# A change to a kernel

A Trainium2 kernel in raw Bass. Each change is traced through the code before it is run; then its result is given, and at the end why.

## The inputs

From the reference program:

~~~python
D_MODEL = 1024
BATCH = 1
SEQ = 512
DEPTH = 2
CHUNK = 64
N_MIXERS = 4
GROUP_WIDTH = D_MODEL // N_MIXERS
MIX_WIDTH = N_MIXERS * GROUP_WIDTH
GM_HEADS = 4
GM_HEAD_DIM = GROUP_WIDTH // GM_HEADS
GM_BLOCK = 128
MLA_HEADS = 4
MLA_NOPE_DIM = 64
MLA_ROPE_DIM = 32
MLA_QK_DIM = MLA_NOPE_DIM + MLA_ROPE_DIM
MLA_V_DIM = GROUP_WIDTH // MLA_HEADS
MLA_Q_RANK = 192
MLA_KV_RANK = 128
ROPE_THETA = 10000.0
ATTN_BLOCK = 128
S5_GROUP = 16
S5_GROUPS = GROUP_WIDTH // S5_GROUP
S5_STATE = 64
S5_DT_MIN = 1e-3
S5_DT_MAX = 1e-1
HG_HEADS = 4
HG_DK = GROUP_WIDTH // HG_HEADS
HG_DV = GROUP_WIDTH // HG_HEADS
D_FF = 2816
CONV_W = 3
DN_ALPHA = (2 * DEPTH) ** 0.25
DN_BETA = (8 * DEPTH) ** -0.25
ADA_SCALE = 0.25
IN_SIZES = (GROUP_WIDTH, GROUP_WIDTH, MLA_Q_RANK, MLA_KV_RANK, MLA_ROPE_DIM,
            GROUP_WIDTH, GROUP_WIDTH, GROUP_WIDTH, GROUP_WIDTH, GROUP_WIDTH)
IN_COLS = sum(IN_SIZES)
IN_SPLITS = tuple(sum(IN_SIZES[:i + 1]) for i in range(len(IN_SIZES) - 1))
~~~

The reference program's inputs, by name, type and shape:

~~~text
x: float32 [1, 512, 1024]
c: float32 [1, 1024]
ln_in_g: float32 [1024]
ln_in_b: float32 [1024]
hg_lb_logits: float32 [2, 256]
w_ada: float32 [2, 1024, 6144]
b_ada: float32 [2, 6144]
w_in: float32 [2, 1024, 2144]
gm_ln_g: float32 [2, 256]
gm_ln_b: float32 [2, 256]
gm_ws: float32 [2, 4, 128, 128]
gm_bs: float32 [2, 4, 128]
mla_q_norm: float32 [2, 192]
mla_kv_norm: float32 [2, 128]
mla_w_uq: float32 [2, 192, 384]
mla_w_ukv: float32 [2, 128, 512]
s5_a_re: float32 [2, 16, 64]
s5_a_im: float32 [2, 16, 64]
s5_b_re: float32 [2, 16, 64, 16]
s5_b_im: float32 [2, 16, 64, 16]
s5_c_re: float32 [2, 16, 16, 64]
s5_c_im: float32 [2, 16, 16, 64]
s5_d: float32 [2, 256]
s5_log_step: float32 [2, 16]
s5_w_glu: float32 [2, 256, 256]
s5_b_glu: float32 [2, 256]
hg_norm_g: float32 [2, 256]
merge_g: float32 [2, 1024]
w_out: float32 [2, 1024, 1024]
ln1_g: float32 [2, 1024]
ln1_b: float32 [2, 1024]
w_up: float32 [2, 1024, 5632]
conv_w: float32 [2, 3, 5632]
conv_b: float32 [2, 5632]
w_down: float32 [2, 2816, 1024]
ln2_g: float32 [2, 1024]
ln2_b: float32 [2, 1024]
~~~

## The kernel

This version passes the check below. Parts that the changes do not touch are left out, as marked.

~~~python
from contextlib import ExitStack
import concourse.bass as bass
from concourse import mybir
F32 = mybir.dt.float32
F32R = mybir.dt.float32r
I32 = mybir.dt.int32
ALU = mybir.AluOpType
ACT = mybir.ActivationFunctionType
AX_X = mybir.AxisListType.X
P = 128
D = 1024
T = 512
L = 2
KD = D // P
NB = T // P
CHUNK = 64
NCH = T // CHUNK
GW = 256
CT = GW // P
QR = 192
QH = QR // 2
ROPE = 32
NOPE = 64
QK = NOPE + ROPE
HEADS = 4
HD = 64
ST = 8
DFF = 2816
KF = DFF // P
NP2 = KF // 2
ALPHA = (2 * L) ** 0.25
SCALE = float(QK) ** -0.5
LEVELS = [32, 16, 8, 4, 2, 1]
NEG = -1.0e30
MAGIC = 12582912.0
TWO_PI = 6.283185
(U0, U1, F0, F1, Q0, Q1, I0, I1, G0, G1, CKV, CQ0, CQ1, AV0, AV1, AU0, AU1) = range(17)
NPROJ = 17
ORDER = [("win", j) for j in range(NPROJ)] + [("out", m) for m in range(KD)] + \
    [("up", m) for m in range(2 * KF)] + [("down", k) for k in range(KF)]
POS = {c: n for n, c in enumerate(ORDER)}
RING = 4
AHEAD = RING - 1
SLOT = KD * P
NCHUNK = len(ORDER)
NVIRT = -(-NCHUNK // RING) * RING
SLOT_TOTAL = [len(range(s, NCHUNK, RING)) for s in range(RING)]
FIRST_OUT, FIRST_UP, FIRST_DOWN = POS[("out", 0)], POS[("up", 0)], POS[("down", 0)]
NSPLIT = NCHUNK - FIRST_OUT
SCRATCH = 24064
MOD_L = 48
MOD_PRE = MOD_BODY = L * MOD_L // (L + 1)
MOD_EARLY = 8
ARING = 2
assert MOD_PRE * (L + 1) == L * MOD_L and MOD_PRE % ARING == 0
DOWN_DONE = [KD - 1] + list(range(KD - 1))
def mods_after(j):
    if j < MOD_EARLY // 2:
        return range(2 * j, 2 * j + 2)
    if 6 <= j < 6 + ST:
        return range(MOD_EARLY + 3 * (j - 6), MOD_EARLY + 3 * (j - 5))
    return range(0)
PA = [("b_ada", 48), ("gm_g", GW), ("gm_b", GW), ("gm_ws", HEADS * P), ("gm_bs", CT * P),
      ("q_norm", 2), ("kv_norm", 1), ("w_uq", 2 * HEADS * QK), ("w_uqs", 2 * HEADS * ROPE), ("w_ukv", 2 * GW),
      ("s5_are", CT * 64), ("s5_aim", CT * 64), ("s5_ls", CT * 64), ("s5_bre", CT * 64), ("s5_bim", CT * 64),
      ("s5_cre", ST * 16), ("s5_cim", ST * 16), ("s5_sre", ST), ("s5_sim", ST), ("s5_sls", ST),
      ("s5_d", CT), ("w_glu", CT * GW), ("b_glu", CT), ("hg_lb", CT * L), ("hg_sel", CT * L), ("hg_g", CT),
      ("merge", KD), ("ln1_g", KD), ("ln1_b", KD)]
PB = [("conv_w", 3 * 2 * KF), ("conv_b", 2 * KF), ("ln2_g", KD), ("ln2_b", KD), ("ln2_a", 1)]
CF = [("rope_c", T), ("rope_s", T), ("iota", T), ("reset", T), ("ident", P), ("ones", P), ("head", 2), ("nhead", 2),
      ("pair", 2), ("half_pi", 1), ("mask_q", P), ("mask_k", P), ("levels", 7 * P), ("lng", KD), ("lnb", KD)]
def offsets(pack):
    at, o = {}, 0
    for name, n in pack:
        at[name] = (o, n)
        o += n
    return at, o
PA_AT, PA_N = offsets(PA)
PB_AT, PB_N = offsets(PB)
CF_AT, CF_N = offsets(CF)
def trunk(nc, x, consts, c_row, par_a, par_b, w_ada, w_in, w_out, w_up, w_down, out):
    ctx = ExitStack()
    with ctx:
        def sb(name, shape, dt=F32):
            return ctx.enter_context(nc.sbuf_tensor(name, shape, dt))
        banks = [ctx.enter_context(nc.psum_tensor(f"bank{i}", [P, T], F32)) for i in range(8)]
        def twins(name, shape):
            with nc.sbuf_tensor(name, shape, F32) as plain:
                pass
            return plain, sb(name + "_r", shape, F32R)
        xa = sb("xa", [P, KD, T])
        hm, hm_r = twins("hm", [P, KD, T])
        ym, ym_r = twins("ym", [P, KD, T])
        ring, ring_r = twins("ring", [P, RING, SLOT])
        ada = sb("ada", [P, ARING, D])
        silu_c = sb("silu_c", [P, D])
        mods = sb("mods", [P, L * MOD_L])
# ... lines 98 to 100 left out
        mod = sb("mod", [P, 40])
        s1c = sb("s1c", [P, KD])
        s2c = sb("s2c", [P, KD])
        g1p = sb("g1p", [P, KD])
        g2p = sb("g2p", [P, KD])
        ga = sb("ga", [P, 2, KD])
        st = sb("st", [P, 64])
        small = sb("small", [P, 96])
        scr, scr_r = twins("scr", [P, SCRATCH])
        idle = sb("idle", [P, 128])
        taken = [0]
        def carve(n, at=None):
            a = taken[0] if at is None else at
            if at is None:
                taken[0] += n
            assert a + n <= SCRATCH, a + n
            return scr[:, a:a + n]
        def tiles(ap, n, w=T):
            return ap.rearrange("p (n w) -> p n w", w=w)
# ... lines 120 to 158 left out
        hf = tiles(carve(KF * T, 0), KF)
        cv0 = wh0 + RING * SLOT
        cv = tiles(carve(6 * T, cv0), 6)
        hs0 = cv0 + 6 * T
        hs = tiles(scr_r[:, hs0:hs0 + 4 * T], 4)
        assert hs0 + 4 * T <= taken[0] - 2 * T and taken[0] == SCRATCH
        def sems(*names):
            return {n: ctx.enter_context(nc.semaphore(n)) for n in names}
        ada_in = [ctx.enter_context(nc.semaphore(f"ada_in{i}")) for i in range(ARING)]
        landed = [ctx.enter_context(nc.semaphore(f"landed{i}")) for i in range(RING)]
        S = {
            **sems("const_in", "para_in", "parb_in", "x_in", "chunk_used", "c_in", "layer_done", "mixers_done", "out_done"),
            **sems("dve_chain", "act_chain", "pool_chain"),
# ... lines 172 to 174 left out
            **sems("s5_ang", "s5_trig", "s5_par", "s5_turn", "s5_tab", "s5_b", "s5_pin", "s5_bp", "s5_pout", "s5_h", "s5_c",
                   "s5_y", "s5_gelu", "s5_glu", "s5_gate", "s5_done"),
# ... lines 177 to 185 left out
        def p_a(name, a=0, n=None):
            o, w = PA_AT[name]
            return pa[:, o + a:o + (w if n is None else a + n)]
        def p_b(name, a=0, n=None):
            o, w = PB_AT[name]
            return pb[:, o + a:o + (w if n is None else a + n)]
        def c_f(name, a=0, n=None):
            o, w = CF_AT[name]
            return cf[:, o + a:o + (w if n is None else a + n)]
        ident = c_f("ident")
        ones = c_f("ones")
# ... lines 197 to 200 left out
        def idle_col():
            carried[0] += 1
            return idle[:, carried[0] - 1:carried[0]]
        def wait_apart(eng, s, value):
            eng.wait_ge(s, value)
            carry[eng]()
        class Chain:
            def __init__(self, eng, s, per_layer):
                self.eng, self.s, self.per, self.l, self.n, self.base = eng, s, per_layer, 0, 0, 0
            def post(self, ins):
                self.n += 1
                ins.then_inc(self.s, 1)
                return ins
            def settle(self):
                self.eng.wait_ge(self.s, self.l * self.per + (self.base + self.n))
            def settle_apart(self):
                wait_apart(self.eng, self.s, self.l * self.per + (self.base + self.n))
            def link(self, ins):
                self.post(ins)
                self.settle()
            def layer(self, l):
                self.base, self.n, self.l = self.base + self.n, 0, l
            def close(self, ins):
                assert self.per > self.n, self.n
                ins.then_inc(self.s, self.per - self.n)
        @block.sync
        def _(sp):
            sp.dma_start(silu_c[:, :], c_row).then_inc(S["c_in"], 16)
            sp.dma_start(cf[:, :], consts).then_inc(S["const_in"], 16)
            sp.dma_start(xa[:, :, :], x).then_inc(S["x_in"], 16)
            for i in range(MOD_PRE):
                if i >= ARING:
                    sp.wait_ge(S["ada_used"], i - ARING + 1)
                sp.dma_start(ada[:, i % ARING, :], w_ada[0, i]).then_inc(ada_in[i % ARING], 16)
            with sp.Fori(0, L) as l:
                sp.wait_ge(S["mixers_done"], l + 1)
                sp.dma_start(pa[:, :], par_a[l]).then_inc(S["para_in"], 16)
                def load(n):
                    kind, j = ORDER[n]
                    sp.wait_ge(S["chunk_used"], l * NVIRT + (n + 1))
                    src = {"win": w_in, "out": w_out, "up": w_up, "down": w_down}[kind]
                    sp.dma_start(ring[:, n % RING, :], src[l, j]).then_inc(landed[n % RING], 16)
                for n in range(FIRST_UP):
                    load(n)
                    if n == 4:
                        sp.wait_ge(S["layer_done"], l + 1)
                        sp.dma_start(pb[:, :], par_b[l]).then_inc(S["parb_in"], 16)
                    for i in mods_after(n):
                        sp.wait_ge(S["ada_used"], l * MOD_BODY + (MOD_PRE + i - ARING + 1))
                        sp.dma_start(ada[:, i % ARING, :], w_ada[l + 1, i]).then_inc(ada_in[i % ARING], 16)
                used0 = sp.snap(l * NVIRT + (FIRST_UP + 1))
                with sp.Fori(0, NP2) as i:
                    used = sp.snap(used0 + i * 4)
                    need = [used] + [sp.snap(used + r) for r in range(1, 4)]
                    for r in range(4):
                        n = FIRST_UP + r
                        sp.wait_ge(S["chunk_used"], need[r])
                        sp.dma_start(ring[:, n % RING, :], w_up[l, i * 4 + r]).then_inc(landed[n % RING], 16)
                for n in range(FIRST_DOWN, NCHUNK):
                    load(n)
            sp.wait_ge(S["ln_x"], (2 * L + 1) * KD)
            sp.dma_start(out, xa[:, :, :]).then_inc(S["out_done"], 16)
            sp.wait_ge(S["out_done"], 16)
        @block.tensor
        def _(pe):
            mm = nc.tensor.matmul
            carry[pe] = lambda: mm(banks[7][:, 63:64], ones, ones[:, 0:1], start=True, stop=True)
            def chunk(l, n):
                need = l * (16 * SLOT_TOTAL[n % RING]) + 16 * (n // RING + 1)
                pe.wait_ge(landed[n % RING], need)
                return ring[:, n % RING, :].rearrange("p (k m) -> p k m", m=P)
            def parts(n):
                return [a[:, n % RING, :].rearrange("p (k m) -> p k m", m=P) for a in (wh, ring_r)]
            def thrice(dst, w_hi, w_lo, x_hi, x_lo, start, stop):
                first = mm(dst, w_hi, x_hi, start=start, stop=False)
                mm(dst, w_lo, x_hi, start=False, stop=False)
                return first, mm(dst, w_hi, x_lo, start=False, stop=stop)
            def row_stats(src, nk, rows, col, rhs):
                w = rhs.shape[-1]
                for b in range(NB):
                    for k in range(nk):
                        last = mm(banks[7][:, col + w * b:col + w * (b + 1)], src[0:rows, k, b * P:(b + 1) * P],
                                  rhs, start=(k == 0), stop=(k == nk - 1))
                return last
            def norm_stats(before, n, k):
                pe.wait_ge(S["ln_sq"], before * KD + (n + 1))
                for src, col in ((xa, 64), (hm, 68)):
                    for b in range(NB):
                        last = mm(banks[7][:, col + b:col + b + 1], src[:, k, b * P:(b + 1) * P], ones[:, 0:1],
                                  start=(n == 0 and col + b == 64), stop=(n == KD - 1), skip_group_check=True)
                if n == KD - 1:
                    last.then_inc(S["ln_stat"], 1)
            def norm_spread(n):
                pe.wait_ge(S["ln_diag"], n)
                for r in range(2):
                    last = mm(banks[r][:, :], ones, dg[:, r, :], start=True, stop=True)
                last.then_inc(S["ln_bcast"], 1)
# ... lines 298 to 302 left out
            with pe.Fori(0, L) as l:
                for k in range(KD):
                    pe.wait_ge(S["h_ready"], (2 * l) * KD + (k + 1))
                def s5_b(t):
                    if t == 0:
                        pe.wait_ge(S["s5_par"], 1 + l)
                        pe.wait_ge(S["proj_out"], l * NPROJ + U1 + 1)
                    else:
                        pe.wait_ge(S["s5_pin"], l * ST + t)
                    c, q = t // 4, t % 4
                    rows = slice(32 * q, 32 * q + 32)
                    for r in range(2):
                        last = mm(banks[2 + r][:, :], bd[rows, r, c, :], ym[rows, 4 + c, :], start=True, stop=True,
                                  tile_position=(32 * q, 0))
                    last.then_inc(S["s5_b"], 1)
                def s5_c(t):
                    pe.wait_ge(S["s5_h"], l * ST + (t + 1))
                    c, q = t // 4, t % 4
                    rows = slice(32 * q, 32 * q + 32)
                    for r in range(2):
                        last = mm(banks[4 + c][rows, :], cbd[:, r, t, :], hh[:, r, :], start=(r == 0), stop=(r == 1))
                    last.then_inc(S["s5_c"], 1)
# ... lines 325 to 458 left out
                def scores(i):
                    h, b = i // NB, i % NB
                    if i == 0:
                        pe.wait_ge(S["q_out"], l * HEADS + HEADS)
                        pe.wait_ge(S["v_out"], l * NB + NB)
                        pe.wait_ge(S["k_out"], l * HEADS + HEADS)
                    if i >= 2:
                        pe.wait_ge(S["sc_exp"], l * 16 + i - 1)
                    mm(banks[i % 2][:, 0:(b + 1) * P], qh[0:QK, h, b * P:(b + 1) * P], kt[0:QK, h, 0:(b + 1) * P],
                       start=True, stop=False, skip_group_check=True)
                    mm(banks[i % 2][:, b * P:(b + 1) * P], c_f("mask_q")[0:1, :], c_f("mask_k")[0:1, :], start=False,
                       stop=True, skip_group_check=True).then_inc(S["sc_mm"], 1)
                def turn(i):
                    b = i % NB
                    pe.wait_ge(S["sc_norm"], l * 16 + i + 1)
                    if i >= 2:
                        pe.wait_ge(S["pt_out"], l * 16 + i - 1)
                    for k in range(b + 1):
                        last = nc.tensor.transpose(banks[2 + i % 2][:, k * P:(k + 1) * P], pp[:, i % 2, k * P:(k + 1) * P],
                                                   ident)
                    last.then_inc(S["pt_mm"], 1)
                def values(i):
                    h, b = i // NB, i % NB
                    pe.wait_ge(S["pt_out"], l * 16 + i + 1)
                    for k in range(b + 1):
                        last = mm(banks[4 + h // 2][64 * (h % 2):64 * (h % 2) + 64, b * P:(b + 1) * P],
                                  vb[:, k, h * HD:(h + 1) * HD], ptt[:, i % 2, k * P:(k + 1) * P],
                                  start=(k == 0), stop=(k == b))
                    last.then_inc(S["pv_mm"], 1)
# ... lines 488 to 529 left out
                with pe.Fori(0, NP2) as i:
                    for r in range(4):
# ... lines 532 to 539 left out
                        last.then_inc(S["up_mm"], 1)
                def down(k, slot, half, f_need, w_need):
                    pe.wait_ge(S["f_lo"], f_need)
                    pe.wait_ge(S["w_lo"], w_need)
# ... lines 544 to 561 left out
                pe.wait_ge(S["ln_sq"], (2 * l + 2) * KD + 1)
                mm(banks[7][:, 63:64], ones, ones[:, 0:1], start=True, stop=True).then_inc(S["chunk_used"], NVIRT - NCHUNK)
                for n, k in enumerate(DOWN_DONE):
                    norm_stats(2 * l + 2, n, k)
                norm_spread(2 * l + 3)
        @block.vector
        def _(v):
            V = nc.vector
            carry[v] = lambda: V.memset(idle_col(), 0.0)
            ch = Chain(v, S["dve_chain"], 1024)
            def norm(n):
# ... lines 573 to 589 left out
                    ch.post(V.tensor_tensor(xa[:, k, :], xa[:, k, :], banks[0][:, :], ALU.mult))
                ch.settle()
                for k in range(KD):
                    V.tensor_tensor(xa[:, k, :], xa[:, k, :], banks[1][:, :], ALU.subtract).then_inc(S["ln_normed"], 1)
            def modulation(f, dst):
                slot = f % ARING
                v.wait_ge(ada_in[slot], 16 * (f // ARING + 1))
                V.scalar_tensor_tensor(ada[:, slot, :], ada[:, slot, :], 1.0, silu_c[:, :], ALU.mult, ALU.mult,
                                       accum_out=dst).then_inc(S["ada_used"], 1)
            def modulation_body(l, i):
                slot = i % ARING
                v.wait_ge(ada_in[slot], l * (16 * MOD_BODY // ARING) + 16 * ((MOD_PRE + i) // ARING + 1))
                V.scalar_tensor_tensor(ada[:, slot, :], ada[:, slot, :], 1.0, silu_c[:, :], ALU.mult, ALU.mult,
                                       accum_out=mods[:, bass.ds(l * MOD_BODY + (MOD_PRE + i), 1)])\
                    .then_inc(S["ada_used"], 1)
            def rows_rstd(n_stat, n_sd, cols, width, inv_n, eps, dst):
                v.wait_ge(S["r_stat"], n_stat)
                V.tensor_scalar(st[:, dst:dst + width], banks[7][:, cols:cols + width], inv_n, eps, ALU.mult, ALU.add)\
                    .then_inc(S["r_var"], 1)
                v.wait_ge(S["r_sd"], n_sd)
                ch.link(V.reciprocal(st[:, dst:dst + width], st[:, dst:dst + width]))
            def diagonals(r, cols, last_inc):
                for b in range(NB):
                    ins = V.tensor_scalar(dg[:, r, b * P:(b + 1) * P], ident, st[:, cols[b]:cols[b] + 1], None, ALU.mult)
                if last_inc:
                    ins.then_inc(S["r_diag"], 1)
            v.wait_ge(S["const_in"], 16)
            V.tensor_scalar(ga[:, :, :], c_f("lng", 0, 2 * KD).rearrange("p (a b) -> p a b", a=2), ALPHA, None, ALU.mult)\
# ... lines 618 to 622 left out
            for i in range(2 * KD, MOD_PRE):
                modulation(i, mods[:, i:i + 1])
            V.memset(small[:, 88:89], 0.0).then_inc(S["up_conv"], 4)
            V.memset(small[:, 89:90], 0.0).then_inc(S["up_h"], 2)
            V.memset(small[:, 90:91], 0.0).then_inc(S["mixers_done"], 1)
            V.memset(small[:, 91:92], 0.0).then_inc(S["layer_done"], 1)
            with v.Fori(0, L) as l:
                ch.layer(l)
                v.wait_ge(S["ln_x"], (2 * l + 1) * KD)
                v.wait_ge(S["para_in"], 16 * l + 16)
                W = lambda i: sp_[:, i * P:(i + 1) * P]
                are, aim = p_a("s5_are"), p_a("s5_aim")
                v.wait_ge(S["s5_ang"], 3 * l + 1)
                ch.post(V.tensor_tensor(W(1), W(0), are, ALU.mult))
                ch.post(V.tensor_tensor(W(2), W(0), aim, ALU.mult))
# ... lines 638 to 644 left out
                ch.link(V.scalar_tensor_tensor(W(3), W(3), MAGIC, W(2), ALU.subtract, ALU.subtract))
                V.scalar_tensor_tensor(W(4), W(3), -1.0, W(3), ALU.mult, ALU.max).then_inc(S["s5_ang"], 1)
                v.wait_ge(S["s5_trig"], l + 1)
                ch.post(V.tensor_tensor(W(6), W(5), W(6), ALU.mult))
# ... lines 649 to 687 left out
                lb, omlb = small[:, 40:42], small[:, 42:44]
                ch.post(V.tensor_tensor(small[:, 44:46], lg[:, :, 0], lg[:, :, 1], ALU.max))
                ch.settle()
                for j in range(L):
                    ins = V.tensor_tensor(small[:, 46 + 2 * j:48 + 2 * j], lg[:, :, j], small[:, 44:46], ALU.subtract)
                ins.then_inc(S["s5_par"], 1)
                v.wait_ge(S["s5_ang"], 3 * l + 3)
                ch.link(V.tensor_tensor(small[:, 50:52], small[:, 46:48], small[:, 48:50], ALU.add))
                ch.link(V.reciprocal(small[:, 50:52], small[:, 50:52]))
                ch.link(V.tensor_tensor(small[:, 52:54], small[:, 48:50], small[:, 50:52], ALU.mult))
                sel = p_a("hg_sel").rearrange("p (c j) -> p c j", j=L)
                ch.link(V.tensor_tensor(lb, small[:, 52:54], sel[:, :, 1], ALU.mult))
                ch.link(V.tensor_scalar(omlb, lb, -1.0, 1.0, ALU.mult, ALU.add))
                v.wait_ge(S["ada_used"], l * MOD_BODY + MOD_PRE)
                ch.post(V.tensor_tensor(mod[:, 0:16], mods[:, bass.ds(l * MOD_L, 16)], p_a("b_ada", 0, 16), ALU.add))
                ch.settle()
                V.tensor_scalar(s1c[:, :], mod[:, 8:16], 1.0, 1.0 / ALPHA, ALU.add, ALU.mult).then_inc(S["mod_ready"], 1)
                def s5_in(t):
                    v.wait_ge(S["s5_b"], l * ST + t + 1)
                    v.wait_ge(S["s5_tab"], l * ST + t + 1)
                    if t:
                        v.wait_ge(S["s5_bp"], l * ST + t)
                    ch.post(V.tensor_tensor(pin[:, 0, :], banks[2][:, :], cos_t[:, t, :], ALU.mult))
                    ch.post(V.tensor_tensor(pin[:, 1, :], banks[3][:, :], sin_t[:, t, :], ALU.mult))
                    ch.post(V.tensor_tensor(pin[:, 2, :], banks[3][:, :], cos_t[:, t, :], ALU.mult))
                    ch.settle()
                    V.tensor_tensor(pin[:, 3, :], banks[2][:, :], sin_t[:, t, :], ALU.mult).then_inc(S["s5_pin"], 1)
# ... lines 715 to 727 left out
                def s5_skip(c):
                    v.wait_ge(S["s5_c"], l * ST + 4 * c + 4)
                    V.scalar_tensor_tensor(ym[:, 4 + c, :], ym[:, 4 + c, :], p_a("s5_d", c, 1), banks[4 + c][:, :],
                                           ALU.mult, ALU.add).then_inc(S["s5_y"], 1)
# ... lines 732 to 737 left out
                            modulation_body(l, MOD_EARLY + 3 * t + i)
                    if t:
                        s5_out(t - 1)
                s5_skip(0)
                s5_skip(1)
                v.wait_ge(S["ada_used"], l * MOD_BODY + (MOD_PRE + MOD_BODY))
                ch.post(V.tensor_tensor(mod[:, 16:40], mods[:, bass.ds(l * MOD_L + 16, 24)], p_a("b_ada", 16, 24), ALU.add))
                ch.post(V.tensor_tensor(g2p[:, :], mods[:, bass.ds(l * MOD_L + 40, 8)], p_a("b_ada", 40, 8), ALU.add))
                ch.settle()
                ch.post(V.tensor_scalar(g2p[:, :], g2p[:, :], 1.0, None, ALU.add))
                ch.post(V.tensor_scalar(g1p[:, :], mod[:, 16:24], 1.0, None, ALU.add))
                V.tensor_scalar(s2c[:, :], mod[:, 32:40], 1.0, 1.0 / ALPHA, ALU.add, ALU.mult).then_inc(S["mod_ready"], 1)
                V.tensor_scalar(ga[:, :, :], p_a("ln1_g", 0, 2 * KD).rearrange("p (a b) -> p a b", a=2), ALPHA, None,
                                ALU.mult).then_inc(S["ln_par"], 1)
                v.wait_ge(S["proj_out"], l * NPROJ + F1 + 1)
                for c in range(CT):
                    ch.post(V.tensor_scalar(bc[:, c, :], sg[:, c, :], omlb[:, c:c + 1], lb[:, c:c + 1], ALU.mult, ALU.add))
                ch.settle()
                for c in range(CT):
                    ch.post(V.tensor_scalar(kc[:, c, :], bc[:, c, :], -1.0, 1.0, ALU.mult, ALU.add))
                ch.settle()
# ... lines 759 to 763 left out
                    ch.post(V.tensor_tensor_scan(bc[:, c, :], c_f("reset"), sg[:, c, :], 0.0, ALU.mult, ALU.add))
# ... lines 765 to 864 left out
                ch.post(V.tensor_tensor(kk, kk, c_f("rope_c")[NOPE:QK, :], ALU.mult))
                ch.post(V.tensor_tensor(ks, ks, c_f("rope_s")[NOPE:QK, :], ALU.mult))
# ... lines 867 to 871 left out
                    ch.post(V.tensor_tensor(qh[0:QK, h, :], banks[2 * (h % 2)][0:QK, :], c_f("rope_c")[0:QK, :], ALU.mult))
# ... lines 873 to 877 left out
                def softmax_max(i):
                    b = i % NB
                    v.wait_ge(S["sc_mm"], l * 16 + i + 1)
                    ch.link(V.tensor_reduce(st[:, 48 + i % 2:49 + i % 2], banks[i % 2][:, 0:(b + 1) * P], AX_X, ALU.max))
                    if i >= 2:
                        v.wait_ge(S["sc_exp"], l * 16 + i - 1)
                    V.tensor_scalar(st[:, 50 + i % 2:51 + i % 2], st[:, 48 + i % 2:49 + i % 2], -SCALE, None, ALU.mult).then_inc(S["sc_max"], 1)
                def softmax_norm(i):
                    b = i % NB
                    v.wait_ge(S["sc_exp"], l * 16 + i + 1)
                    ch.link(V.reciprocal(st[:, 54 + i % 2:55 + i % 2], st[:, 52 + i % 2:53 + i % 2]))
                    V.tensor_scalar(pp[:, i % 2, 0:(b + 1) * P], pp[:, i % 2, 0:(b + 1) * P], st[:, 54 + i % 2:55 + i % 2],
                                    None, ALU.mult).then_inc(S["sc_norm"], 1)
# ... lines 891 to 913 left out
                    ch.post(V.tensor_tensor(avt[:, b, :], avt[:, b, :], p_a("gm_g"), ALU.mult))
                ch.settle()
                for b in range(NB):
                    ins = V.tensor_tensor(avt[:, b, :], avt[:, b, :], p_a("gm_b"), ALU.add)
# ... lines 918 to 922 left out
                        ch.post(V.tensor_tensor(kc[:, c, cols], banks[2 + c][:, cols], p_a("gm_bs", c * P, P), ALU.add))
# ... lines 924 to 977 left out
                def inner_low(half, tile, need):
                    v.wait_ge(S["f_hi"], need)
                    V.tensor_tensor(hs[:, 2 + half, :], tile, hs[:, half, :].bitcast(F32), ALU.subtract).then_inc(S["f_lo"], 1)
# ... lines 981 to 990 left out
                norm(2 * l + 3)
                V.memset(small[:, 94:95], 0.0).then_inc(S["layer_done"], 1)
                ch.close(V.memset(idle_col(), 0.0))
        @block.scalar
        def _(a):
            A = nc.scalar.activation
            carry[a] = lambda: A(idle_col(), c_f("half_pi"), ACT.Identity)
            ch = Chain(a, S["act_chain"], 256)
            def norm_square(before, n, k):
                if before is not None:
                    a.wait_ge(S["resid"], before + (n + 1))
                A(hm[:, k, :], xa[:, k, :], ACT.Square).then_inc(S["ln_sq"], 1)
            def norm(n):
                a.wait_ge(S["ln_var"], n)
                A(st[:, 8:12], st[:, 8:12], ACT.Sqrt).then_inc(S["ln_sd"], 1)
                a.wait_ge(S["ln_par"], n)
                for k in range(KD):
                    a.wait_ge(S["ln_normed"], (n - 1) * KD + (k + 1))
                    A(xa[:, k, :], xa[:, k, :], ACT.Identity, scale=ga[:, 0, k:k + 1], bias=ga[:, 1, k:k + 1])\
                        .then_inc(S["ln_x"], 1)
            a.wait_ge(S["const_in"], 16)
            a.wait_ge(S["c_in"], 16)
            A(silu_c[:, :], silu_c[:, :], ACT.Silu).then_inc(S["silu_ready"], 1)
            a.wait_ge(S["x_in"], 16)
            for k in range(KD):
                norm_square(None, k, k)
            norm(1)
            def weights_high(l, q):
                n = FIRST_OUT + q
                a.wait_ge(landed[n % RING], l * (16 * SLOT_TOTAL[n % RING]) + 16 * (n // RING + 1))
                A(wh[:, n % RING, :], ring[:, n % RING, :], ACT.Identity).then_inc(S["w_hi"], 1)
            with a.Fori(0, L) as l:
                ch.layer(l)
                W = lambda i: sp_[:, i * P:(i + 1) * P]
                a.wait_ge(S["para_in"], 16 * l + 16)
                A(W(0), p_a("s5_ls"), ACT.Exp)
                A(small[:, 24:32], p_a("s5_sls"), ACT.Exp).then_inc(S["s5_ang"], 1)
                a.wait_ge(S["s5_ang"], 3 * l + 2)
                A(W(5), W(1), ACT.Exp)
                A(small[:, 32:40], small[:, 0:8], ACT.Exp)
                A(W(6), W(4), ACT.Sin, scale=-TWO_PI, bias=c_f("half_pi"))
                A(W(7), W(3), ACT.Sin, scale=-TWO_PI).then_inc(S["s5_trig"], 1)
                for t in range(ST):
                    a.wait_ge(S["s5_turn"], l * ST + t + 1)
                    ch.link(A(cos_t[:, t, :], sin_t[:, t, :], ACT.Abs))
                    A(sin_t[:, t, :], sin_t[:, t, :], ACT.Sin, scale=-TWO_PI)
                    A(cos_t[:, t, :], cos_t[:, t, :], ACT.Sin, scale=-TWO_PI, bias=c_f("half_pi")).then_inc(S["s5_tab"], 1)
                a.wait_ge(S["s5_par"], l + 1)
                A(small[:, 46:50], small[:, 46:50], ACT.Exp).then_inc(S["s5_ang"], 1)
                for j in range(NPROJ):
                    a.wait_ge(S["proj_mm"], l * NPROJ + j + 1)
                    bank = banks[j % 2]
                    tok = bank[:, :].rearrange("p (b n) -> p b n", n=P)
                    if j in (U0, U1):
                        A(ym[:, 4 + j - U0, :], bank[:, :], ACT.Identity).then_inc(S["proj_out"], 1)
                    elif j in (F0, F1):
                        A(sg[:, j - F0, :], bank[:, :], ACT.Sigmoid).then_inc(S["proj_out"], 1)
# ... lines 1048 to 1051 left out
                    elif j in (G0, G1):
                        A(ym[:, 6 + j - G0, :], bank[:, :], ACT.Sigmoid).then_inc(S["proj_out"], 1)
                    elif j == CKV:
                        A(ckv[:, 0, :], bank[:, :], ACT.Identity).then_inc(S["proj_out"], 1)
# ... lines 1056 to 1060 left out
                    else:
                        A(ym[:, j - AU0, :], bank[:, :], ACT.Gelu_apprx_tanh).then_inc(S["proj_out"], 1)
                for c in range(CT):
                    a.wait_ge(S["s5_y"], l * CT + c + 1)
                    A(ym[:, 4 + c, :], ym[:, 4 + c, :], ACT.Gelu_apprx_tanh).then_inc(S["s5_gelu"], 1)
                a.wait_ge(S["s5_glu"], l + 1)
                A(pout[:, 0, :], banks[0][:, :], ACT.Sigmoid, bias=p_a("b_glu", 0, 1))
# ... lines 1068 to 1074 left out
                A(qe[:, 0, :], bc[:, 0, :], ACT.Exp)
                A(qe[:, 1, :], bc[:, 1, :], ACT.Exp).then_inc(S["hg_exp"], 1)
                a.wait_ge(S["hg_ktr"], l + 1)
                A(ketok[:, 0, :], banks[2][:, :], ACT.Identity)
                A(ketok[:, 1, :], banks[3][:, :], ACT.Identity).then_inc(S["hg_ktok"], 1)
                for s in range(2 * len(LEVELS)):
                    a.wait_ge(S["hg_larg"], l * 12 + s + 1)
                    A(ee[:, s % 2, :], ee[:, s % 2, :], ACT.Exp).then_inc(S["hg_lexp"], 1)
                a.wait_ge(S["hg_omm"], l + 1)
                A(ke[:, 0, :], banks[4][:, :], ACT.Square)
# ... lines 1085 to 1093 left out
                for h in range(HEADS):
                    a.wait_ge(S["k_mm"], l * HEADS + h + 1)
                    A(kt[0:NOPE, h, :], banks[4 + h % 2][0:NOPE, :], ACT.Identity).then_inc(S["k_out"], 1)
                for b in range(NB):
                    a.wait_ge(S["v_mm"], l * NB + b + 1)
                    A(vb[:, b, :], (banks[6] if b % 2 == 0 else banks[4])[:, 0:GW], ACT.Identity).then_inc(S["v_out"], 1)
                def soft_exp(i):
                    b = i % NB
                    a.wait_ge(S["sc_max"], l * 16 + i + 1)
                    if i >= 2:
                        a.wait_ge(S["pt_mm"], l * 16 + i - 1)
                        a.wait_ge(S["sc_norm"], l * 16 + i - 1)
                    A(pp[:, i % 2, 0:(b + 1) * P], banks[i % 2][:, 0:(b + 1) * P], ACT.Exp, scale=SCALE,
                      bias=st[:, 50 + i % 2:51 + i % 2], accum_out=st[:, 52 + i % 2:53 + i % 2]).then_inc(S["sc_exp"], 1)
                def turned(i):
                    b = i % NB
                    a.wait_ge(S["pt_mm"], l * 16 + i + 1)
                    if i >= 2:
                        a.wait_ge(S["pv_mm"], l * 16 + i - 1)
                    A(ptt[:, i % 2, 0:(b + 1) * P], banks[2 + i % 2][:, 0:(b + 1) * P], ACT.Identity).then_inc(S["pt_out"], 1)
# ... lines 1114 to 1135 left out
                for k in range(KD):
                    a.wait_ge(S["y_out"], l * KD + (k + 1))
                    A(yh[:, k, :], ym[:, k, :], ACT.Identity).then_inc(S["y_hi"], 1)
                for m in range(KD):
                    weights_high(l, AHEAD + m)
# ... lines 1141 to 1143 left out
                with a.Fori(0, NP2) as i:
                    for r in range(4):
# ... lines 1146 to 1148 left out
                        A(cv[:, r, :], banks[2 + r][:, :], ACT.Identity, scale=pb[:, bass.ds(m * 3 + (o + 2), 1)],
                          bias=pb[:, bass.ds(m + ob, 1)]).then_inc(S["up_tap"], 1)
                        if r % 2:
                            a.wait_ge(S["up_conv"], l * (2 * KF) + i * 4 + r + 1 + 4)
# ... lines 1153 to 1156 left out
                def inner_high(half, tile, need):
                    if need is not None:
                        wait_apart(a, S["down_mm"], need)
                    A(hs[:, half, :], tile, ACT.Identity).then_inc(S["f_hi"], 1)
# ... lines 1161 to 1181 left out
        def _(g):
            G = nc.gpsimd
            carry[g] = lambda: G.tensor_tensor(idle_col(), c_f("half_pi"), c_f("half_pi"), ALU.add)
            g.wait_ge(S["const_in"], 16)
            ch = Chain(g, S["pool_chain"], 64)
            def modulate(l, which, scale, shift):
                for k in range(KD):
                    if k == 0:
                        g.wait_ge(S["mod_ready"], 2 * l + (which + 1))
                    wait_apart(g, S["ln_x"], (2 * l + which) * KD + (k + 1))
                    G.tensor_scalar(hm[:, k, :], xa[:, k, :], scale[:, k:k + 1], shift[:, k:k + 1], ALU.mult, ALU.add)\
                        .then_inc(S["h_ready"], 1)
            with g.Fori(0, L) as l:
                ch.layer(l)
                wait_apart(g, S["s5_ang"], 3 * l + 2)
                for t in range(ST):
                    ch.post(G.tensor_scalar(cos_t[:, t, :], c_f("iota"), small[:, 8 + t:9 + t], 0.0, ALU.mult, ALU.add))
                    ch.settle_apart()
                    ch.post(G.tensor_scalar(sin_t[:, t, :], cos_t[:, t, :], 1.0, MAGIC, ALU.mult, ALU.add))
                    ch.settle_apart()
                    ch.link(G.tensor_scalar(sin_t[:, t, :], sin_t[:, t, :], 1.0, -MAGIC, ALU.mult, ALU.add))
                    G.tensor_tensor(sin_t[:, t, :], sin_t[:, t, :], cos_t[:, t, :], ALU.subtract).then_inc(S["s5_turn"], 1)
                modulate(l, 0, s1c, mod[:, 0:8])
                def add_in(t):
                    g.wait_ge(S["s5_pin"], l * ST + (t + 1))
                    if t:
                        g.wait_ge(S["s5_pout"], l * ST + t)
                    G.tensor_tensor(bp[:, 0, :], pin[:, 0, :], pin[:, 1, :], ALU.add)
                    G.tensor_tensor(bp[:, 1, :], pin[:, 2, :], pin[:, 3, :], ALU.subtract).then_inc(S["s5_bp"], 1)
                def add_out(t):
                    g.wait_ge(S["s5_pout"], l * ST + (t + 1))
                    if t:
                        g.wait_ge(S["s5_c"], l * ST + t)
                    G.tensor_tensor(hh[:, 0, :], pout[:, 0, :], pout[:, 1, :], ALU.subtract)
                    G.tensor_tensor(hh[:, 1, :], pout[:, 2, :], pout[:, 3, :], ALU.add).then_inc(S["s5_h"], 1)
                for t in range(ST + 1):
                    if t < ST:
                        add_in(t)
                    if t:
                        add_out(t - 1)
                G.memset(att[:, :, :], 0.0)
                G.memset(sbd[:, :, :], 0.0).then_inc(S["hg_zero"], 1)
                def weights_low(n, need):
                    g.wait_ge(S["w_hi"], need)
                    G.tensor_tensor(ring_r[:, n % RING, :], ring[:, n % RING, :], wh[:, n % RING, :].bitcast(F32), ALU.subtract)\
                        .then_inc(S["w_lo"], 1)
                for q in range(KD + AHEAD):
                    weights_low(FIRST_OUT + q, l * NSPLIT + (q + 1))
                modulate(l, 1, s2c, mod[:, 24:32])
                q0 = KD + AHEAD
                with g.Fori(0, (NSPLIT - q0) // 4) as i:
                    for r in range(4):
                        weights_low(FIRST_OUT + q0 + r, l * NSPLIT + i * 4 + (q0 + r + 1))
                for q in range(q0 + (NSPLIT - q0) // 4 * 4, NSPLIT):
                    weights_low(FIRST_OUT + q, l * NSPLIT + (q + 1))
                ch.close(G.memset(idle_col(), 0.0))
def kernel(**inputs):
# ... lines 1239 to 1241 left out
    a = {k: np.asarray(v) for k, v in inputs.items()}
    def cols(v):
        return np.swapaxes(v.reshape(*v.shape[:-1], -1, P), -1, -2)
    def chunks(w, nk=KD):
        n = w.shape[2] // P
        return w.reshape(L, nk, P, n, P).transpose(0, 3, 2, 1, 4)
# ... lines 1248 to 1255 left out
    def pad(v):
        out = np.zeros((L, P, v.shape[2]), np.float32)
        out[:, :v.shape[1]] = v
        return out
    wide = lambda v: np.broadcast_to(v.reshape(L, 1, -1), (L, P, v.reshape(L, -1).shape[1]))
    chan = lambda v: np.repeat(v.reshape(L, CT, 8, -1), 16, 2).transpose(0, 2, 1, 3).reshape(L, P, -1)
    stat = lambda v: v.reshape(L, ST, P).transpose(0, 2, 1)
    uq = a["mla_w_uq"].reshape(L, 2, QH, HEADS, QK)
    rot = uq[..., NOPE:]
    uqs = np.concatenate([rot[..., ROPE // 2:], rot[..., :ROPE // 2]], -1)
    ukv = a["mla_w_ukv"].reshape(L, P, HEADS, NOPE + HD)
    ls = a["s5_log_step"]
    par = {
        "b_ada": cols(a["b_ada"]), "gm_g": wide(a["gm_ln_g"]), "gm_b": wide(a["gm_ln_b"]),
        "gm_ws": a["gm_ws"].transpose(0, 3, 1, 2).reshape(L, P, -1),
        "gm_bs": np.repeat(a["gm_bs"].reshape(L, CT, 2, P), HD, 2).transpose(0, 2, 1, 3).reshape(L, P, -1),
        "q_norm": pad(a["mla_q_norm"].reshape(L, 2, QH).transpose(0, 2, 1)), "kv_norm": a["mla_kv_norm"][:, :, None],
        "w_uq": pad(uq.transpose(0, 2, 1, 3, 4).reshape(L, QH, -1)),
        "w_uqs": pad(uqs.transpose(0, 2, 1, 3, 4).reshape(L, QH, -1)),
        "w_ukv": np.concatenate([ukv[..., :NOPE].reshape(L, P, -1), ukv[..., NOPE:].reshape(L, P, -1)], 2),
# ... lines 1276 to 1300 left out
    head = np.stack([p // 64 == g for g in range(2)], 1).astype(float)
    const = {
        "rope_c": rc, "rope_s": rs, "iota": np.tile(t, (P, 1)), "reset": np.tile(t % CHUNK != 0, (P, 1)),
        "ident": np.eye(P), "ones": np.ones((P, P)), "head": head, "nhead": 0.0 - head,
        "pair": np.stack([(p // 16) % 2 == g for g in range(2)], 1), "half_pi": np.full((P, 1), 1.5707963),
        "mask_q": np.tile(p < CHUNK, (P, 1)), "mask_k": np.tile(np.where(p >= CHUNK, NEG, 0.0), (P, 1)),
    }
    s_, t_ = p[:, None], p[None, :]
    const["levels"] = np.stack([(s_ // (2 * w) == t_ // (2 * w)) & (s_ % (2 * w) < w) & (t_ % (2 * w) >= w)
                                for w in LEVELS] + [s_ == t_], 1)
    const = {k: v.astype(np.float32) for k, v in const.items()}
    const.update(lng=cols(a["ln_in_g"]), lnb=cols(a["ln_in_b"]))
    consts = np.concatenate([const[n].reshape(P, w) for n, w in CF], 1)
    arrays = {
        "x": np.swapaxes(a["x"][0].T.reshape(KD, P, T), 0, 1), "consts": consts,
        "c_row": np.broadcast_to(a["c"], (P, D)), "par_a": pack(PA), "par_b": pack(PB),
        "w_ada": a["w_ada"].swapaxes(1, 2).reshape(L + 1, MOD_BODY, P, D), "w_in": chunks(win),
        "w_out": chunks(a["w_out"]), "w_up": chunks(up), "w_down": a["w_down"].reshape(L, KF, P, D),
# ... lines 1319 to 1321 left out
    for n, v in arrays.items():
# ... lines 1323 to 1326 left out
        args.append(nc.dram_tensor(f"in_{n}", v.shape, mybir.dt.from_np(v.dtype), kind="ExternalInput").ap())
    args.append(nc.dram_tensor("out_0", (P, KD, T), F32, kind="ExternalOutput").ap())
# ... lines 1329 to 1333 left out
~~~

## The check

Each version is built for the chip and then run in the instruction-level simulator with its race detector on. The run must end, and the outputs must be finite and agree with the reference within bounds. A version can fail by a data race, a semaphore race, a deadlock, NaN or inf, wrong values, a read of memory that it has not written, or a refusal by the build. The simulator fills memory that was never written with NaN and refuses most reads of bytes that still belong to an earlier tile.

## Change 1, to the kernel above

~~~diff
--- before.py
+++ after.py
@@ -60,14 +60,14 @@
     if 6 <= j < 6 + ST:
         return range(MOD_EARLY + 3 * (j - 6), MOD_EARLY + 3 * (j - 5))
     return range(0)
-PA = [("b_ada", 48), ("gm_g", GW), ("gm_b", GW), ("gm_ws", HEADS * P), ("gm_bs", CT * P),
+PA = [("gm_g", GW), ("gm_b", GW), ("gm_ws", HEADS * P), ("gm_bs", CT * P),
       ("q_norm", 2), ("kv_norm", 1), ("w_uq", 2 * HEADS * QK), ("w_uqs", 2 * HEADS * ROPE), ("w_ukv", 2 * GW),
       ("s5_are", CT * 64), ("s5_aim", CT * 64), ("s5_ls", CT * 64), ("s5_bre", CT * 64), ("s5_bim", CT * 64),
       ("s5_cre", ST * 16), ("s5_cim", ST * 16), ("s5_sre", ST), ("s5_sim", ST), ("s5_sls", ST),
       ("s5_d", CT), ("w_glu", CT * GW), ("b_glu", CT), ("hg_lb", CT * L), ("hg_sel", CT * L), ("hg_g", CT),
       ("merge", KD), ("ln1_g", KD), ("ln1_b", KD)]
 PB = [("conv_w", 3 * 2 * KF), ("conv_b", 2 * KF), ("ln2_g", KD), ("ln2_b", KD), ("ln2_a", 1)]
-CF = [("rope_c", T), ("rope_s", T), ("iota", T), ("reset", T), ("ident", P), ("ones", P), ("head", 2), ("nhead", 2),
+CF = [("b_ada", L * MOD_L), ("rope_c", T), ("rope_s", T), ("iota", T), ("reset", T), ("ident", P), ("ones", P), ("head", 2), ("nhead", 2),
       ("pair", 2), ("half_pi", 1), ("mask_q", P), ("mask_k", P), ("levels", 7 * P), ("lng", KD), ("lnb", KD)]
 def offsets(pack):
     at, o = {}, 0
@@ -162,6 +162,9 @@
         hs0 = cv0 + 6 * T
         hs = tiles(scr_r[:, hs0:hs0 + 4 * T], 4)
         assert hs0 + 4 * T <= taken[0] - 2 * T and taken[0] == SCRATCH
+        early = [ym[:, 2 * i:2 * i + 2, :].rearrange("p a t -> p (a t)") for i in range(KD // 2)]
+        early += [scr[:, i * D:(i + 1) * D] for i in range((SCRATCH - 2 * T) // D)]
+        early = early[:MOD_PRE - 2 * ARING]
         def sems(*names):
             return {n: ctx.enter_context(nc.semaphore(n)) for n in names}
         ada_in = [ctx.enter_context(nc.semaphore(f"ada_in{i}")) for i in range(ARING)]
@@ -227,9 +230,13 @@
         def _(sp):
             sp.dma_start(silu_c[:, :], c_row).then_inc(S["c_in"], 16)
             sp.dma_start(cf[:, :], consts).then_inc(S["const_in"], 16)
-            sp.dma_start(xa[:, :, :], x).then_inc(S["x_in"], 16)
             for i in range(MOD_PRE):
-                if i >= ARING:
+                if i < len(early):
+                    sp.dma_start(early[i], w_ada[0, i]).then_inc(ada_in[i % ARING], 16)
+                    if i == 3:
+                        sp.dma_start(xa[:, :, :], x).then_inc(S["x_in"], 16)
+                    continue
+                if i >= len(early) + ARING:
                     sp.wait_ge(S["ada_used"], i - ARING + 1)
                 sp.dma_start(ada[:, i % ARING, :], w_ada[0, i]).then_inc(ada_in[i % ARING], 16)
             with sp.Fori(0, L) as l:
@@ -594,8 +601,8 @@
             def modulation(f, dst):
                 slot = f % ARING
                 v.wait_ge(ada_in[slot], 16 * (f // ARING + 1))
-                V.scalar_tensor_tensor(ada[:, slot, :], ada[:, slot, :], 1.0, silu_c[:, :], ALU.mult, ALU.mult,
-                                       accum_out=dst).then_inc(S["ada_used"], 1)
+                w = early[f] if f < len(early) else ada[:, slot, :]
+                V.scalar_tensor_tensor(w, w, 1.0, silu_c[:, :], ALU.mult, ALU.mult, accum_out=dst).then_inc(S["ada_used"], 1)
             def modulation_body(l, i):
                 slot = i % ARING
                 v.wait_ge(ada_in[slot], l * (16 * MOD_BODY // ARING) + 16 * ((MOD_PRE + i) // ARING + 1))
@@ -691,17 +698,6 @@
                 for j in range(L):
                     ins = V.tensor_tensor(small[:, 46 + 2 * j:48 + 2 * j], lg[:, :, j], small[:, 44:46], ALU.subtract)
                 ins.then_inc(S["s5_par"], 1)
-                v.wait_ge(S["s5_ang"], 3 * l + 3)
-                ch.link(V.tensor_tensor(small[:, 50:52], small[:, 46:48], small[:, 48:50], ALU.add))
-                ch.link(V.reciprocal(small[:, 50:52], small[:, 50:52]))
-                ch.link(V.tensor_tensor(small[:, 52:54], small[:, 48:50], small[:, 50:52], ALU.mult))
-                sel = p_a("hg_sel").rearrange("p (c j) -> p c j", j=L)
-                ch.link(V.tensor_tensor(lb, small[:, 52:54], sel[:, :, 1], ALU.mult))
-                ch.link(V.tensor_scalar(omlb, lb, -1.0, 1.0, ALU.mult, ALU.add))
-                v.wait_ge(S["ada_used"], l * MOD_BODY + MOD_PRE)
-                ch.post(V.tensor_tensor(mod[:, 0:16], mods[:, bass.ds(l * MOD_L, 16)], p_a("b_ada", 0, 16), ALU.add))
-                ch.settle()
-                V.tensor_scalar(s1c[:, :], mod[:, 8:16], 1.0, 1.0 / ALPHA, ALU.add, ALU.mult).then_inc(S["mod_ready"], 1)
                 def s5_in(t):
                     v.wait_ge(S["s5_b"], l * ST + t + 1)
                     v.wait_ge(S["s5_tab"], l * ST + t + 1)
@@ -741,14 +737,21 @@
                 s5_skip(0)
                 s5_skip(1)
                 v.wait_ge(S["ada_used"], l * MOD_BODY + (MOD_PRE + MOD_BODY))
-                ch.post(V.tensor_tensor(mod[:, 16:40], mods[:, bass.ds(l * MOD_L + 16, 24)], p_a("b_ada", 16, 24), ALU.add))
-                ch.post(V.tensor_tensor(g2p[:, :], mods[:, bass.ds(l * MOD_L + 40, 8)], p_a("b_ada", 40, 8), ALU.add))
+                ch.post(V.tensor_tensor(mod[:, 16:40], mods[:, bass.ds(l * MOD_L + 16, 24)], c_f("b_ada")[:, bass.ds(l * MOD_L + 16, 24)], ALU.add))
+                ch.post(V.tensor_tensor(g2p[:, :], mods[:, bass.ds(l * MOD_L + 40, 8)], c_f("b_ada")[:, bass.ds(l * MOD_L + 40, 8)], ALU.add))
                 ch.settle()
                 ch.post(V.tensor_scalar(g2p[:, :], g2p[:, :], 1.0, None, ALU.add))
                 ch.post(V.tensor_scalar(g1p[:, :], mod[:, 16:24], 1.0, None, ALU.add))
                 V.tensor_scalar(s2c[:, :], mod[:, 32:40], 1.0, 1.0 / ALPHA, ALU.add, ALU.mult).then_inc(S["mod_ready"], 1)
                 V.tensor_scalar(ga[:, :, :], p_a("ln1_g", 0, 2 * KD).rearrange("p (a b) -> p a b", a=2), ALPHA, None,
                                 ALU.mult).then_inc(S["ln_par"], 1)
+                v.wait_ge(S["s5_ang"], 3 * l + 3)
+                ch.link(V.tensor_tensor(small[:, 50:52], small[:, 46:48], small[:, 48:50], ALU.add))
+                ch.link(V.reciprocal(small[:, 50:52], small[:, 50:52]))
+                ch.link(V.tensor_tensor(small[:, 52:54], small[:, 48:50], small[:, 50:52], ALU.mult))
+                sel = p_a("hg_sel").rearrange("p (c j) -> p c j", j=L)
+                ch.link(V.tensor_tensor(lb, small[:, 52:54], sel[:, :, 1], ALU.mult))
+                ch.link(V.tensor_scalar(omlb, lb, -1.0, 1.0, ALU.mult, ALU.add))
                 v.wait_ge(S["proj_out"], l * NPROJ + F1 + 1)
                 for c in range(CT):
                     ch.post(V.tensor_scalar(bc[:, c, :], sg[:, c, :], omlb[:, c:c + 1], lb[:, c:c + 1], ALU.mult, ALU.add))
@@ -1030,14 +1033,18 @@
                 A(small[:, 32:40], small[:, 0:8], ACT.Exp)
                 A(W(6), W(4), ACT.Sin, scale=-TWO_PI, bias=c_f("half_pi"))
                 A(W(7), W(3), ACT.Sin, scale=-TWO_PI).then_inc(S["s5_trig"], 1)
-                for t in range(ST):
+                def turning(t):
                     a.wait_ge(S["s5_turn"], l * ST + t + 1)
                     ch.link(A(cos_t[:, t, :], sin_t[:, t, :], ACT.Abs))
                     A(sin_t[:, t, :], sin_t[:, t, :], ACT.Sin, scale=-TWO_PI)
                     A(cos_t[:, t, :], cos_t[:, t, :], ACT.Sin, scale=-TWO_PI, bias=c_f("half_pi")).then_inc(S["s5_tab"], 1)
-                a.wait_ge(S["s5_par"], l + 1)
-                A(small[:, 46:50], small[:, 46:50], ACT.Exp).then_inc(S["s5_ang"], 1)
                 for j in range(NPROJ):
+                    if j < ST // 2:
+                        turning(2 * j)
+                        turning(2 * j + 1)
+                    if j == ST // 2:
+                        a.wait_ge(S["s5_par"], l + 1)
+                        A(small[:, 46:50], small[:, 46:50], ACT.Exp).then_inc(S["s5_ang"], 1)
                     a.wait_ge(S["proj_mm"], l * NPROJ + j + 1)
                     bank = banks[j % 2]
                     tok = bank[:, :].rearrange("p (b n) -> p b n", n=P)
@@ -1186,13 +1193,20 @@
             ch = Chain(g, S["pool_chain"], 64)
             def modulate(l, which, scale, shift):
                 for k in range(KD):
-                    if k == 0:
-                        g.wait_ge(S["mod_ready"], 2 * l + (which + 1))
+                    if k == 0 and which:
+                        g.wait_ge(S["mod_ready"], l + 1)
                     wait_apart(g, S["ln_x"], (2 * l + which) * KD + (k + 1))
                     G.tensor_scalar(hm[:, k, :], xa[:, k, :], scale[:, k:k + 1], shift[:, k:k + 1], ALU.mult, ALU.add)\
                         .then_inc(S["h_ready"], 1)
             with g.Fori(0, L) as l:
                 ch.layer(l)
+                wait_apart(g, S["ada_used"], l * MOD_L + 2 * KD)
+                ch.post(G.tensor_tensor(mod[:, 0:16], mods[:, bass.ds(l * MOD_L, 16)],
+                                        c_f("b_ada")[:, bass.ds(l * MOD_L, 16)], ALU.add))
+                ch.settle_apart()
+                ch.post(G.tensor_scalar(s1c[:, :], mod[:, 8:16], 1.0, 1.0 / ALPHA, ALU.add, ALU.mult))
+                ch.settle_apart()
+                modulate(l, 0, s1c, mod[:, 0:8])
                 wait_apart(g, S["s5_ang"], 3 * l + 2)
                 for t in range(ST):
                     ch.post(G.tensor_scalar(cos_t[:, t, :], c_f("iota"), small[:, 8 + t:9 + t], 0.0, ALU.mult, ALU.add))
@@ -1201,7 +1215,6 @@
                     ch.settle_apart()
                     ch.link(G.tensor_scalar(sin_t[:, t, :], sin_t[:, t, :], 1.0, -MAGIC, ALU.mult, ALU.add))
                     G.tensor_tensor(sin_t[:, t, :], sin_t[:, t, :], cos_t[:, t, :], ALU.subtract).then_inc(S["s5_turn"], 1)
-                modulate(l, 0, s1c, mod[:, 0:8])
                 def add_in(t):
                     g.wait_ge(S["s5_pin"], l * ST + (t + 1))
                     if t:
@@ -1266,7 +1279,7 @@
     ukv = a["mla_w_ukv"].reshape(L, P, HEADS, NOPE + HD)
     ls = a["s5_log_step"]
     par = {
-        "b_ada": cols(a["b_ada"]), "gm_g": wide(a["gm_ln_g"]), "gm_b": wide(a["gm_ln_b"]),
+        "gm_g": wide(a["gm_ln_g"]), "gm_b": wide(a["gm_ln_b"]),
         "gm_ws": a["gm_ws"].transpose(0, 3, 1, 2).reshape(L, P, -1),
         "gm_bs": np.repeat(a["gm_bs"].reshape(L, CT, 2, P), HD, 2).transpose(0, 2, 1, 3).reshape(L, P, -1),
         "q_norm": pad(a["mla_q_norm"].reshape(L, 2, QH).transpose(0, 2, 1)), "kv_norm": a["mla_kv_norm"][:, :, None],
@@ -1309,7 +1322,7 @@
     const["levels"] = np.stack([(s_ // (2 * w) == t_ // (2 * w)) & (s_ % (2 * w) < w) & (t_ % (2 * w) >= w)
                                 for w in LEVELS] + [s_ == t_], 1)
     const = {k: v.astype(np.float32) for k, v in const.items()}
-    const.update(lng=cols(a["ln_in_g"]), lnb=cols(a["ln_in_b"]))
+    const.update(b_ada=cols(a["b_ada"].reshape(-1)), lng=cols(a["ln_in_g"]), lnb=cols(a["ln_in_b"]))
     consts = np.concatenate([const[n].reshape(P, w) for n, w in CF], 1)
     arrays = {
         "x": np.swapaxes(a["x"][0].T.reshape(KD, P, T), 0, 1), "consts": consts,
~~~

### Trace

1. Hunks in order.
   - `b_ada` moves from `PA` (48 columns) to `CF` (`L * MOD_L` = 96).
   - `early` is added: views of `ym` and `scr` as landing places for `w_ada` slices.
   - sync prologue: early DMAs into those views on `ada_in[i % ARING]`; the `x` DMA comes after i = 3; the first `ada_used` wait moves.
   - `modulation` reads and writes `early[f]` in place.
   - The vector block loses the lb/omlb work and the `mod[:, 0:16]`/`s1c` work; lb/omlb reappears after `ln_par`; bias reads go to `c_f("b_ada")`.
   - scalar: `turning` is interleaved with j = 0..3, and the `small[:, 46:50]` Exp is at j = 4.
   - gpsimd: computes `mod[:, 0:16]` and `s1c`, modulates before the tables, and `mod_ready` is now counted once per layer.
   - host: packing of `b_ada` follows.

2. Space, in bytes per partition. `xa`, `hm`, `ym`, `ring`: 65536. `ada` 8192, `silu_c` 4096, `mods` 384, small tensors and `idle` 1504, `scr` 96256. Sum 175968. PA is now 4289 columns, 17156; PB 193, 772; CF 3575, 14300. Total 208196 against about 208 KiB. The net growth is 192 bytes, so the printed tensors fit; lines 98 to 100 are left out and presumably hold the three packs.

3. Does the moved bias index correctly? `cols(a["b_ada"].reshape(-1))` gives 12288/128 = 96 columns, and column l*48 + i is chunk i of layer l. Reads at `l * MOD_L + 16` with width 24 and at `+ 40` with width 8 match `mods`. gpsimd waits `const_in` 16 at its start, and the vector block does too. These values are right.

4. Size of `early`. `KD // 2` = 4 views of `ym`, each 2*512 = 1024 columns. `(24064 - 1024) // 1024` = 22 views of `scr`, up to column 22528. That is 26; the cut at 32 - 4 = 28 does not shorten it. `MOD_PRE` = 2*48//3 = 32, so i = 26..31 use the `ada` ring. i = 26 and 27 go out unwaited into slots 0 and 1; i = 28 waits `ada_used` >= 27, meaning f = 26 is done with slot 0; i = 31 waits 30. The ring reuse is sound.

5. Could `early` bytes be overwritten by their next user? scalar's `A(W(0), ...)` waits `para_in`, whose DMA waits `mixers_done` >= 1, raised by a vector memset placed after all 32 modulations. gpsimd's tables wait `s5_ang` 3*0+2, raised by the vector block within the layer. `ym` is next written at j = U0 after `turning(0)`, which needs `s5_turn`, hence also `s5_ang`. The views end at 22528 and stay clear of the last 1024 columns. Most of the lines naming the carves are left out, but the printed writers come after the modulations.

6. What tells `modulation(f)` that its slice landed? The wait is `v.wait_ge(ada_in[slot], 16 * (f // ARING + 1))`. In the old prologue, DMA i waited `ada_used` >= i - 1 before issue. For i = 2 that meant f = 0 had been consumed, so each `ada_in` semaphore had one DMA in flight. Now the branch `if i < len(early)` issues and does `continue`, with no wait for i = 0..25. `ada_in[0]` gets i = 0, 2, ..., 24, which is 13 DMAs, and `ada_in[1]` gets 13 too, all outstanding together. i = 26 and 27 add one each, unwaited.

7. Run it. f = 0 waits `ada_in[0]` >= 16. Each [128, 1024] copy spreads over 16 SDMA engines, each posting +1 when its part lands. If engine 0 has finished its parts of i = 0 and i = 2 while engine 15 has finished neither, the count reaches 16 with two from engine 0 and none from engine 15. `V.scalar_tensor_tensor(w, w, ...)` on `early[0]` then reads partitions not yet written. A middle trip, f = 12, waits 112, which can likewise be filled by i = 14's increments. At f = 24 the wait is 208, which i = 26 can help fill.

8. Does a shared issuing queue close it? All are issued by sync. The Trainium skill, in its page on DMA, says completion is not FIFO per issuing engine, and for two DMAs in flight on one semaphore says the wait for 16·(k+1) can pass before DMA k has landed, asking for one semaphore per in-flight slot. No other wait in `modulation` covers the slice: `silu_ready`, where present, concerns `silu_c`, and the earlier `const_in` concerns `cf`. So different increments can meet these waits, and no printed line orders them.

9. The remaining places, first `ada_used` on gpsimd: `l * MOD_L + 2 * KD` is 16 at l = 0 and 64 at l = 1. Vector raises 32 in the prologue and 32 per layer, so 64 is met at the end of layer 0's modulations, covering columns up to 63; layer 1 needs 48..63. The count holds, and all increments come from one engine.

10. gpsimd's new chain: `mod` add, `settle_apart`, `s1c`, `settle_apart`, then `modulate(l, 0, ...)`. That is 2 posts plus 24 for the tables, under 64. The removed `mod_ready` wait is replaced by this chain, and `hm[:, k, :]` is still behind `ln_x`, which follows the norm's readers of `hm`. `mod_ready` now reaches l + 1, matching the `which` = 1 wait.

11. Can scalar block for ever? At j = 0 it needs `s5_turn` 1 and 2; gpsimd reaches the tables after `modulate`, needing only `ln_x`, `ada_used` and `s5_ang` 3l+2, none of which need a projection. Before j = 4 it needs `s5_par`, raised by vector before `s5_in(0)`. Vector's `s5_in` needs `s5_tab` up to 8, all posted before j = 4. The third `s5_ang` increment comes at j = 4 and vector waits for it only after the S5 steps. No cycle appears in the printed lines.

12. Moved lb/omlb: still computed after `s5_ang` 3l+3 and before the first `omlb` use on `bc`. `p_a("hg_sel")` remains from the same `pa`. This closes.

13. Weighing: arithmetic, space and the handoffs hold. The fault is in the prologue: up to 14 DMAs per `ada_in` semaphore are in flight, and every early `modulation` wait below their total can be satisfied by another DMA's increments. A race on the early slices' bytes follows from it, but the semaphore comes first. The forecast is a semaphore race, met at the first modulations; the doubt is whether the detector treats same-queue DMAs as ordered.

Verdict before the run: it fails with a semaphore race (chance of passing: 22 in 100).

### Result

The version failed with a semaphore race.

~~~text
SemaphoreRace: DVE (I-2709) waits for semaphore $100 ada_in0 >= 16, which can be met by SP (I-54) (incremented it to 16) and also by SP (I-79) (incremented it to 208): on hardware the wait may pass after either.
~~~

## Trying a fix

Step 6 found it: I-54, to 16, fits the first DMA on `ada_in0`; I-79, to 208, fits its thirteenth, i = 24. I-2709 is `modulation(0)` waiting for 16. Waits must count everything possibly in flight; seven semaphores do, waiting for whole groups of at most four slices.

~~~diff
--- before.py
+++ after.py
@@ -169,4 +169,5 @@
             return {n: ctx.enter_context(nc.semaphore(n)) for n in names}
         ada_in = [ctx.enter_context(nc.semaphore(f"ada_in{i}")) for i in range(ARING)]
+        early_in = [ctx.enter_context(nc.semaphore(f"early_in{i}")) for i in range(-(-len(early) // 4))]
         landed = [ctx.enter_context(nc.semaphore(f"landed{i}")) for i in range(RING)]
         S = {
@@ -233,5 +234,5 @@
             for i in range(MOD_PRE):
                 if i < len(early):
-                    sp.dma_start(early[i], w_ada[0, i]).then_inc(ada_in[i % ARING], 16)
+                    sp.dma_start(early[i], w_ada[0, i]).then_inc(early_in[i // 4], 16)
                     if i == 3:
                         sp.dma_start(xa[:, :, :], x).then_inc(S["x_in"], 16)
@@ -601,10 +602,14 @@
             def modulation(f, dst):
                 slot = f % ARING
-                v.wait_ge(ada_in[slot], 16 * (f // ARING + 1))
-                w = early[f] if f < len(early) else ada[:, slot, :]
+                if f < len(early):
+                    v.wait_ge(early_in[f // 4], 16 * min(4, len(early) - f // 4 * 4))
+                    w = early[f]
+                else:
+                    v.wait_ge(ada_in[slot], 16 * ((f - len(early)) // ARING + 1))
+                    w = ada[:, slot, :]
                 V.scalar_tensor_tensor(w, w, 1.0, silu_c[:, :], ALU.mult, ALU.mult, accum_out=dst).then_inc(S["ada_used"], 1)
             def modulation_body(l, i):
                 slot = i % ARING
-                v.wait_ge(ada_in[slot], l * (16 * MOD_BODY // ARING) + 16 * ((MOD_PRE + i) // ARING + 1))
+                v.wait_ge(ada_in[slot], l * (16 * MOD_BODY // ARING) + 16 * ((MOD_PRE - len(early) + i) // ARING + 1))
                 V.scalar_tensor_tensor(ada[:, slot, :], ada[:, slot, :], 1.0, silu_c[:, :], ALU.mult, ALU.mult,
                                        accum_out=mods[:, bass.ds(l * MOD_BODY + (MOD_PRE + i), 1)])\
~~~

Six groups wait for 64 and the last, of two slices, for 32, so no increment on their semaphores goes uncounted. `ada_in` then carries only i = 26 to 31, three DMAs per slot, and the body's waits start at 64 instead of 272; its transfers remain paced by `ada_used`. Seven more semaphores should fit, though the left-out names prevent a full count. A scratch overlap or another handoff hidden by the early stop is the larger risk. Chance of passing: 80 in 100.

The patched version passed the check.

The pass confirms that the grouped counts and the rebased `ada_in` waits hold together in the simulator; the patched version was not run on a chip. It cures the fault but gives up some overlap: f = 0 now waits for i = 0..3. "its transfers remain paced by `ada_used`" is true only from i = 28: i = 26 and 27 go out unwaited, one per slot. The room for seven semaphores was guessed from left-out names. "Waits must count everything possibly in flight" is stricter than the rule: an increment that a wait does not count is also safe when it is ordered after the wait, or after the increments that the wait counts. The early loads of change 1 had neither order.

## Why change 1 failed

The deciding rule is on the Trainium skill's page on DMA: two DMAs in flight on one semaphore can satisfy a wait before the earlier one has landed. A wait for their whole sum leaves no increment uncounted. In the passing kernel `sp.wait_ge(S["ada_used"], i - ARING + 1)` kept one load in flight per semaphore. The page reports stale reads from this on trn2, so a chip could read stale data; the failing version was not run on one.

The trace in hindsight. The forecast before the first run was right. Steps 6 to 8 decided it and hold: no wait before the early issues, a wait that later loads can fill, and no completion order from a shared issuing queue. Step 13's doubt, whether loads on one queue count as ordered, is settled by the message for this wait: the checker does not order their increments on `ada_in0`. Step 2 rested on left-out declarations for the packs and step 5 on left-out carves. The patched version keeps the `early` views and passes, which supports step 5's conclusion in the simulator.

To carry over. When a change drops the wait that throttled a series of DMAs, count how many can then be outstanding on each completion semaphore; with more than one, a wait that leaves some of their increments uncounted does not show that any particular load has landed.
